# A change to a kernel

A Trainium2 kernel in Tile. Each change is traced through the code before it is run; then its result is given, and at the end why.

## The reference

~~~python
import numpy as np
import jax
import jax.numpy as jnp
from jax import lax
D_MODEL = 1024
BATCH = 1
SEQ = 1024
DEPTH = 2
HEAD_DIM = 64
N_MIXERS = 2
A_Q_HEADS = 16
A_KV_HEADS = 4
A_HALF_WINDOW = 128
B_GROUPS = ((128, 1), (512, 4), (2048, 16))
B_Q_HEADS = 8
B_KV_HEADS = 2
D_FF = -(-8 * D_MODEL // (3 * 256)) * 256
A_QKV = (A_Q_HEADS + 2 * A_KV_HEADS) * HEAD_DIM
B_QKV = len(B_GROUPS) * (B_Q_HEADS + 2 * B_KV_HEADS) * HEAD_DIM
A_OUT = A_Q_HEADS * HEAD_DIM
B_OUT = B_Q_HEADS * HEAD_DIM
N_A_LAYERS = (DEPTH + 1) // 2
N_B_LAYERS = DEPTH // 2
RMS_EPS = 1e-6
NEG = -1e30
kernel_name = "hybrid_window_dilated_alibi_encoder"
def rmsnorm(x, g):
    xf = x.astype(jnp.float32)
    y = xf * lax.rsqrt(jnp.mean(xf * xf, axis=-1, keepdims=True) + RMS_EPS)
    return (y * g.astype(jnp.float32)).astype(x.dtype)
def alibi_slopes(n):
    return jnp.asarray(2.0 ** (-8.0 * np.arange(1, n + 1) / n), dtype=jnp.float32)
def banded_attention(q, k, v, half_window, slopes, dist_scale, sink=None):
    n, L, hkv, g, dh = q.shape
    blk = half_window
    nb = -(-L // blk)
    lp = nb * blk
    qb = jnp.pad(q, ((0, 0), (0, lp - L), (0, 0), (0, 0), (0, 0))).reshape(n, nb, blk, hkv, g, dh)
    pad_kv = ((0, 0), (blk, lp - L + blk), (0, 0), (0, 0))
    kb = jnp.pad(k, pad_kv).reshape(n, nb + 2, blk, hkv, dh)
    vb = jnp.pad(v, pad_kv).reshape(n, nb + 2, blk, hkv, dh)
    kw = jnp.concatenate([kb[:, :-2], kb[:, 1:-1], kb[:, 2:]], axis=2)
    vw = jnp.concatenate([vb[:, :-2], vb[:, 1:-1], vb[:, 2:]], axis=2)
    rel = jnp.arange(3 * blk)[None, :] - blk - jnp.arange(blk)[:, None]
    kpos = jnp.arange(nb)[:, None] * blk - blk + jnp.arange(3 * blk)[None, :]
    mask = (jnp.abs(rel) <= half_window)[None] & ((kpos >= 0) & (kpos < L))[:, None, :]
    dist = (dist_scale * jnp.abs(rel)).astype(jnp.float32)
    bias = -slopes.astype(jnp.float32)[:, :, None, None] * dist
    s = jnp.einsum('nbqhgd,nbkhd->nbhgqk', qb, kw,
                   preferred_element_type=jnp.float32) * (dh ** -0.5) + bias
    s = jnp.where(mask[None, :, None, None], s, NEG)
    m = s.max(axis=-1)
    if sink is not None:
        sk = sink.astype(jnp.float32)[:, :, None]
        m = jnp.maximum(m, sk)
    p = jnp.exp(s - m[..., None])
    l = p.sum(axis=-1)
    if sink is not None:
        l = l + jnp.exp(sk - m)
    o = jnp.einsum('nbhgqk,nbkhd->nbqhgd', p, vw.astype(jnp.float32))
    o = o / jnp.moveaxis(l, -1, 2)[..., None]
    lse = jnp.moveaxis(m + jnp.log(l), -1, 2)
    o = o.reshape(n, lp, hkv, g, dh)[:, :L].astype(q.dtype)
    lse = lse.reshape(n, lp, hkv, g)[:, :L]
    return o, lse
def to_strided(t, dil):
    b, s = t.shape[:2]
    rest = t.shape[2:]
    t = t.reshape(b, s // dil, dil, *rest)
    return jnp.moveaxis(t, 2, 1).reshape(b * dil, s // dil, *rest)
def from_strided(t, b, dil):
    l = t.shape[1]
    rest = t.shape[2:]
    t = t.reshape(b, dil, l, *rest)
    return jnp.moveaxis(t, 1, 2).reshape(b, l * dil, *rest)
def windowed_gqa(h, w_in, w_out, sink):
    b, s, _ = h.shape
    gq = A_Q_HEADS // A_KV_HEADS
    dq, dk = A_Q_HEADS * HEAD_DIM, A_KV_HEADS * HEAD_DIM
    qkv = h @ w_in
    q = qkv[..., :dq].reshape(b, s, A_KV_HEADS, gq, HEAD_DIM)
    k = qkv[..., dq:dq + dk].reshape(b, s, A_KV_HEADS, HEAD_DIM)
    v = qkv[..., dq + dk:].reshape(b, s, A_KV_HEADS, HEAD_DIM)
    slopes = alibi_slopes(A_Q_HEADS).reshape(A_KV_HEADS, gq)
    o, _ = banded_attention(q, k, v, A_HALF_WINDOW, slopes, 1, sink.reshape(A_KV_HEADS, gq))
    return o.reshape(b, s, A_OUT) @ w_out
def dilated_attention(h, w_in, w_out):
    b, s, _ = h.shape
    ng = len(B_GROUPS)
    gq = B_Q_HEADS // B_KV_HEADS
    dq, dk = ng * B_Q_HEADS * HEAD_DIM, ng * B_KV_HEADS * HEAD_DIM
    qkv = h @ w_in
    q = qkv[..., :dq].reshape(b, s, ng, B_KV_HEADS, gq, HEAD_DIM)
    k = qkv[..., dq:dq + dk].reshape(b, s, ng, B_KV_HEADS, HEAD_DIM)
    v = qkv[..., dq + dk:].reshape(b, s, ng, B_KV_HEADS, HEAD_DIM)
    slopes = alibi_slopes(ng * B_Q_HEADS).reshape(ng, B_KV_HEADS, gq)
    outs, lses = [], []
    for gi, (window, dil) in enumerate(B_GROUPS):
        half = window // (2 * dil)
        o, lse = banded_attention(to_strided(q[:, :, gi], dil), to_strided(k[:, :, gi], dil),
                                  to_strided(v[:, :, gi], dil), half, slopes[gi], dil)
        outs.append(from_strided(o, b, dil))
        lses.append(from_strided(lse, b, dil))
    alpha = jax.nn.softmax(jnp.stack(lses), axis=0)
    o = jnp.einsum('nbshg,nbshgd->bshgd', alpha,
                   jnp.stack(outs).astype(jnp.float32)).astype(h.dtype)
    return o.reshape(b, s, B_OUT) @ w_out
def swiglu(h, w_in, w_out):
    gu = h @ w_in
    gate, up = jnp.split(gu, 2, axis=-1)
    return (jax.nn.silu(gate) * up) @ w_out
def setup_inputs(seed: int = 0) -> dict:
    key = jax.random.key(seed)
    ks = jax.random.split(key, 16)
    D = D_MODEL
    nrm = lambda k, shape, scale: jax.random.normal(k, shape, jnp.float32) * scale
    return {
        "x": nrm(ks[0], (BATCH, SEQ, D), 1.0),
        "c": nrm(ks[1], (BATCH, D), 1.0),
        "ada_w": nrm(ks[2], (DEPTH, D, 6 * D), 0.5 * D ** -0.5),
        "ada_b": nrm(ks[3], (DEPTH, 6 * D), 0.1),
        "norm_mix": 1.0 + nrm(ks[4], (DEPTH, D), 0.05),
        "norm_ffn": 1.0 + nrm(ks[5], (DEPTH, D), 0.05),
        "ffn_w_in": nrm(ks[6], (DEPTH, D, 2 * D_FF), D ** -0.5),
        "ffn_w_out": nrm(ks[7], (DEPTH, D_FF, D), D_FF ** -0.5),
        "a_w_in": nrm(ks[8], (N_A_LAYERS, D, A_QKV), D ** -0.5),
        "a_w_out": nrm(ks[9], (N_A_LAYERS, A_OUT, D), A_OUT ** -0.5),
        "a_sink": nrm(ks[10], (N_A_LAYERS, A_Q_HEADS), 0.5),
        "b_w_in": nrm(ks[11], (N_B_LAYERS, D, B_QKV), D ** -0.5),
        "b_w_out": nrm(ks[12], (N_B_LAYERS, B_OUT, D), B_OUT ** -0.5),
        "final_norm": 1.0 + nrm(ks[13], (D,), 0.05),
    }
def reference(x, c, ada_w, ada_b, norm_mix, norm_ffn, ffn_w_in, ffn_w_out,
              a_w_in, a_w_out, a_sink, b_w_in, b_w_out, final_norm):
    cond = jax.nn.silu(c)
    for i in range(DEPTH):
        mod = (cond @ ada_w[i] + ada_b[i])[:, None, :]
        sh1, sc1, g1, sh2, sc2, g2 = jnp.split(mod, 6, axis=-1)
        h = rmsnorm(x, norm_mix[i]) * (1 + sc1) + sh1
        j = i // N_MIXERS
        if i % N_MIXERS == 0:
            y = windowed_gqa(h, a_w_in[j], a_w_out[j], a_sink[j])
        else:
            y = dilated_attention(h, b_w_in[j], b_w_out[j])
        x = x + g1 * y
        h = rmsnorm(x, norm_ffn[i]) * (1 + sc2) + sh2
        x = x + g2 * swiglu(h, ffn_w_in[i], ffn_w_out[i])
    return rmsnorm(x, final_norm)
_drawn_inputs = setup_inputs
def setup_inputs(seed=0):
    import zlib
    import numpy as np
    out = dict(_drawn_inputs(seed))
    spreads = {}
    factors = {'norm_mix': 5.23, 'a_sink': 64.0}
    for name, (base, spread) in spreads.items():
        noise = np.random.default_rng([zlib.crc32(name.encode()), seed]).standard_normal(out[name].shape)
        drawn = base * np.exp(spread * noise) if base else spread * noise
        out[name] = jnp.asarray(drawn.astype(out[name].dtype))
    for name, factor in factors.items():
        out[name] = (out[name] * factor).astype(out[name].dtype)
    return out
~~~

## The kernel

This version passes the check below. Parts that the changes do not touch are left out, as marked.

~~~python
from collections import deque
from contextlib import ExitStack
import concourse.bass as bass
import concourse.tile as tile
from concourse import mybir
F = mybir.dt.float32
R = mybir.dt.float32r
I32 = mybir.dt.int32
AF = mybir.ActivationFunctionType
ALU = mybir.AluOpType
AX = mybir.AxisListType
P = 128
D = 1024
KT = D // P
T = 1024
HT = 512
# ... lines 17 to 23 left out
DIST = {"a": (0, 384), 0: (384, 256), 1: (640, 384), 2: (1024, 128)}
DIST_W = 1152
V_NM, V_NF, V_FN, V_C, V_AB = 0, 16, 32, 40, 48
# ... lines 27 to 38 stand in the diff
FFN_T2, FFN_SQ = 3, 2
LATER = (0, 0, 200, 0)
WAITS = (0, 2, 2, 1)
FIRST_D = tuple((d, 1) for d in range(8))
N_MAX = max(n for _, n in FIRST_D)
def f32(ap):
    return ap.bitcast(F)
def halves(t):
    return slice(t * HT, (t + 1) * HT)
def head_rows(par):
    return slice(64 * par, 64 * par + 64), slice(64 - 64 * par, 128 - 64 * par)
def run(steps):
    for _ in steps:
        pass
class Trunk:
# ... lines 54 to 62 stand in the diff
        return self.tc.tile_pool(name=name, bufs=1, space=bass.MemoryType.PSUM, reuse_waits="tile")
    def setup(self):
        nc, ctx, a = self.nc, self.ctx, self.a
# ... lines 66 to 72 stand in the diff
        c = self.const
        self.cst = c.tile([P, C_W], F, name="cst")
        self.vec = c.tile([P, V_W], F, name="vec")
        self.ones = c.tile([P, P], F, name="ones")
        self.cond = c.tile([P, KT], F, name="cond")
        self.mod = c.tile([P, 2, 48], F, name="mod")
# ... lines 79 to 81 left out
        nc.sync.dma_start(self.vec, a["vec"])
        nc.vector.memset(self.ones, 1.0)
        nc.scalar.activation(self.cond, self.vec[:, V_C:V_C + KT], AF.Silu)
# ... lines 85 to 89 left out
    def ada_columns(self, layer, acc, tr, pool, cols):
        nc = self.nc
        n = acc.shape[1] // P
        nc.vector.transpose(tr, acc)
        red = pool.tile([P, 4 * n], F, name="ada_r", tag="ada_r", bufs=2)
        nc.vector.tensor_reduce(red, tr.rearrange("p (b j) -> p b j", j=32), axis=AX.X, op=ALU.add)
        yield
        ps = self.norm_bank()
# ... lines 98 to 100 left out
        bias = self.vec[:, V_AB + 48 * layer:V_AB + 48 * layer + 48]
        nc.vector.tensor_tensor(self.mod[:, layer, cols], ps[:, 0:n], bias[:, cols], op=ALU.add)
    def ada_gain(self, layer, j, k0, k1):
# ... lines 104 to 114 stand in the diff
                s = self.cond[:, k:k + 1]
                if k == 0:
                    nc.vector.tensor_scalar(acc, w, s, None, op0=ALU.mult)
                else:
                    nc.vector.scalar_tensor_tensor(acc, w, s, acc, op0=ALU.mult, op1=ALU.add)
                if k == ADA_LATE:
                    run(rest)
                yield
            rest = self.ada_end(layer, c, acc, pool, bufs)
            next(rest)
# ... lines 125 to 137 stand in the diff
        raw = pool.tile([P, D], F, name="raw", tag="raw", bufs=n)
        self.nc.sync.dma_start(raw, src)
        self.split_w(w, raw)
        return w
    def fetch(self):
        key = self.plan.popleft()
# ... lines 144 to 146 left out
        self.ready.append((key, self.load_w(src, pool.tile([P, 2, D], R, name="w", tag="w", bufs=n))))
    def weight(self, *key):
        while len(self.ready) < len(self.wslots) and self.plan:
            self.fetch()
        got, w = self.ready.popleft()
        assert got == key, (got, key)
        return w
    def new_ssq(self, pool):
        return pool.tile([P, HT], F, name="ssq", tag="ssq", bufs=1)
# ... lines 156 to 164 left out
    def rms(self, ssq, pool, last=False, eng=None):
        nc = self.nc
        ps = self.norm_bank()
        for j in range(4):
            nc.tensor.matmul(ps[:, j:j + 1], lhsT=ssq[:, j * P:(j + 1) * P], rhs=self.ones[:, 0:1], start=True, stop=True)
        st = self.main.tile([P, 3, 4], F, name="st", tag="nst", bufs=2)
        v, y, t = st[:, 0], st[:, 1], st[:, 2]
        nc.scalar.activation(v, ps[:, 0:4], AF.Copy, bias=EPS, scale=1.0 / D)
        e = eng or nc.gpsimd
        e.tensor_scalar(y.bitcast(I32), v.bitcast(I32), -0.5, float(0x5F3759DF), op0=ALU.mult, op1=ALU.add)
        for _ in range(3):
            e.tensor_tensor(t, y, y, op=ALU.mult)
            if eng is nc.vector:
                e.scalar_tensor_tensor(t, t, -0.5, v, op0=ALU.mult, op1=ALU.mult)
                e.scalar_tensor_tensor(y, t, 1.5, y, op0=ALU.add, op1=ALU.mult)
            else:
                e.tensor_tensor(t, t, v, op=ALU.mult)
                e.tensor_scalar(t, t, -0.5, 1.5, op0=ALU.mult, op1=ALU.add)
                e.tensor_tensor(y, y, t, op=ALU.mult)
        dg = pool.tile([P, HT], F, name="dg", tag="t2", bufs=self.t2)
        for j in range(4):
            dj = dg[:, j * P:(j + 1) * P]
            if last:
                nc.scalar.activation(dj, self.ident, AF.Copy, scale=y[:, j:j + 1])
            else:
                nc.vector.tensor_scalar(dj, self.ident, y[:, j:j + 1], None, op0=ALU.mult)
        rb = self.norm_bank()
        nc.tensor.matmul(rb, lhsT=self.ones, rhs=dg, start=True, stop=True)
        return rb
    def htile(self, shape, dtype=R):
        return self.main.tile([P] + shape, dtype, name="h", tag="h", bufs=8)
    def modulate(self, x, k, rb, layer, j, pool, h):
        nc = self.nc
        sh = self.mod[:, layer, 24 * j + k:24 * j + k + 1]
        t = pool.tile([P, HT], F, name="ht", tag="t2", bufs=self.t2)
        nc.vector.scalar_tensor_tensor(t, x, self.gain[:, layer, j, k:k + 1], rb, op0=ALU.mult, op1=ALU.mult)
        nc.scalar.activation(h[0], t, AF.Identity, bias=sh)
        nc.vector.scalar_tensor_tensor(h[1], t, sh, f32(h[0]), op0=ALU.add, op1=ALU.subtract)
    def new_h(self):
        out = []
        for _ in range(KT // 2):
            h = self.htile([2, 2, HT])
            out += [(h[:, 0, 0], h[:, 0, 1]), (h[:, 1, 0], h[:, 1, 1])]
        return out
    def norm_half(self, xs, ssq, layer, j, pool, later=0):
        rb = self.rms(ssq, pool)
        h = self.new_h()
        with self.tc.high_priority(offset=-later):
            for k in range(KT):
                self.modulate(xs[k], k, rb, layer, j, pool, h[k])
        return h
    def acc3(self, ps, w, x, first, last):
        mm = self.nc.tensor.matmul
        mm(ps, lhsT=w[0], rhs=x[0], start=first, stop=False)
        mm(ps, lhsT=w[0], rhs=x[1], start=False, stop=False)
        mm(ps, lhsT=w[1], rhs=x[0], start=False, stop=last)
    def project_steps(self, ps, w, h, n=KT):
        wv = w.rearrange("p s (k f) -> p s k f", f=P)
        for k in range(n):
            if k:
                yield
# ... lines 226 to 234 stand in the diff
        gens = deque(g for g in (second, first) if g is not None)
        n = 0
        while gens:
            g = gens.popleft()
            try:
                next(g)
                gens.append(g)
            except StopIteration as e:
                if g is first:
                    got = e.value
# ... lines 245 to 247 left out
        return got
    def tick(self, at):
        u0, n0 = self.due[0]
        for u, n in self.due[1:]:
# ... lines 252 to 254 left out
            u0, n0 = u, n
        while self.fill and self.made < n0 - 1e-6:
            self.fill_step()
# ... lines 258 to 265 stand in the diff
                self.fill.popleft()
    def project_rows(self, ps, w, h, c):
        ws = [(v[:, 0, k], v[:, 1, k]) for v in w for k in range(v.shape[2])]
        for k in range(KT):
            self.acc3(ps, (h[k][0][:, c], h[k][1][:, c]), ws[k], k == 0, k == KT - 1)
    def residual(self, x, ps, layer, c, d):
        self.nc.vector.scalar_tensor_tensor(x, ps, self.mod[:, layer, c * 8 + d:c * 8 + d + 1], x, op0=ALU.mult, op1=ALU.add)
    def ffn_begin(self, layer, name, n_act, order):
        self.layer, self.n_act = layer, n_act
        self.fes = ExitStack()
        pools = {n: self.fes.enter_context(self.sb(n + "_" + name)) for n in order.split()}
        self.pool, praw, self.pact, self.pact2, self.paux, px0, self.pwo, px1 = (pools[n] for n in ("t2", "raw", "act", "act2", "aux", "x0", "wo", "x1"))
        self.psf = self.fes.enter_context(self.psum("psf_" + name))
# ... lines 279 to 285 stand in the diff
        self.acts, self.wos = {}, {}
        self.bg = None
# ... lines 288 to 296 stand in the diff
    def act_tile(self, f):
        if f not in self.acts:
            pool, n = (self.pact2, 1) if f % self.n_act == 3 else (self.pact, 3)
            self.acts[f] = pool.tile([P, 2, T], R, name="act", tag="act", bufs=n)
        return self.acts[f]
    def swiglu(self, f, t, gate, up):
        nc = self.nc
        act = self.act_tile(f)
        s = self.pool.tile([P, HT], F, name="silu", tag="t2", bufs=self.t2)
        nc.scalar.activation(s, gate, AF.Silu)
        u = self.pool.tile([P, HT], F, name="u", tag="t2", bufs=self.t2)
        nc.vector.tensor_tensor(u, s, up, op=ALU.mult)
        nc.scalar.activation(act[:, 0, halves(t)], u, AF.Copy)
        nc.vector.tensor_tensor(act[:, 1, halves(t)], u, f32(act[:, 0, halves(t)]), op=ALU.subtract)
# ... lines 311 to 315 left out
        for _ in range(KT):
# ... lines 317 to 319 left out
    def up_early(self, layer, spill):
        spill["up"] = {}
        yield from self.up_steps(layer, 0, spill["h"], spill["up"], 0)
# ... lines 323 to 338 left out
    def down(self, fs, finish=None):
        for t in range(2):
            ssq = self.new_ssq(self.pool) if finish else None
# ... lines 342 to 356 left out
    def ffn(self, early, finish):
        todo = []
# ... lines 359 to 367 left out
    def probs(self, psp, att, qs, kh, kl, rows, lo, hi, bias, sink, n, l, width, bufs):
# ... lines 369 to 380 left out
        if sink is not None:
            st = att.tile([P, 2, 4], F, name="st", tag="st", bufs=6)
# ... lines 383 to 397 left out
    def weigh(self, psp, att, pt, chunks, out, low, par):
        nc = self.nc
        own, other = head_rows(par)
        po = psp.tile([P, HT], F, name="ps_o", tag="o", bufs=2)
        todo = []
# ... lines 403 to 406 left out
        for i, (col, v, keys) in enumerate(chunks):
# ... lines 408 to 415 left out
            yield
            if i > 1:
                weigh_chunk()
        for _ in range(WAITS[len(chunks)]):
            yield
        while todo:
            weigh_chunk()
            if todo and len(chunks) < 3:
                yield
        pv = po.rearrange("p (g q) -> p g q", q=P)
        nc.scalar.activation(low, pv[own], AF.Copy)
        nc.vector.tensor_tensor(out, pv[other], low, op=ALU.add)
    def stack_q(self, ps, par, out, view=lambda ap: ap):
# ... lines 429 to 435 stand in the diff
            b = pool.tile([P, 384], F, name="bias", tag="bias", bufs=bufs)
            self.nc.gpsimd.tensor_scalar(b[:, 0:dist.shape[1]], dist, -s, None, op0=ALU.mult)
            bs.append(b)
        return bs
    def out_spill(self, t, d, ps, layer, x_src, x_dst, ssq, pool):
        nc = self.nc
        x = pool.tile([P, HT], F, name="xst", tag="t2", bufs=self.t2)
        nc.sync.dma_start(x, x_src[d, :, halves(t)])
# ... lines 444 to 457 stand in the diff
        att = self.att = self.kqv.enter_context(self.sb("att_a"))
        self.kh = [att.tile([P, T], R, name=f"kh{i}") for i in range(4)]
        self.kl = [att.tile([P, T], R, name=f"kl{i}") for i in range(2)]
        self.vt = att.tile([P, 8, 4, P], R, name="vt")
        self.q = {}
        self.plan.extend(("a_w_q", 1, g) for g in range(4) if 6 + g >= N_FIRST)
# ... lines 464 to 469 left out
        self.plan_up(0, *range(NF))
        if 1 in self.layers:
# ... lines 472 to 479 stand in the diff
                    nc.sync.dma_start(xs[t][i][:, k:k + 2], a["x"][4 * i + k:4 * i + k + 2, :, halves(t)].rearrange("k p q -> p k q"))
            def tiles(t):
                return [xs[t][k // 4][:, k % 4] for k in range(KT)]
            self.norm_bank = lambda: psp.tile([P, HT], F, name="ps_n", tag="n")
# ... lines 484 to 496 stand in the diff
                for i in range(n):
                    w = self.htile([2 * D], F)
                    nc.sync.dma_start(w, a[f"ada_w0_{d0}"][:, 2 * i * D:2 * (i + 1) * D])
# ... lines 500 to 506 stand in the diff
                load_ada(*c)
            for ci, (d0, n) in enumerate(FIRST_D):
                ws = wss[ci]
                if ci + 2 < len(FIRST_D):
# ... lines 511 to 517 stand in the diff
                        nc.vector.tensor_scalar(acc, w, s, None, op0=ALU.mult)
                    elif k < N_DVE:
                        nc.vector.scalar_tensor_tensor(acc, w, s, acc, op0=ALU.mult, op1=ALU.add)
                    else:
                        nc.scalar.activation(acc2 if k == N_DVE else pr, w, AF.Copy, scale=s)
                        if k > N_DVE:
                            nc.gpsimd.tensor_tensor(acc2, acc2, pr, op=ALU.add)
                accs = [acc, acc2] if N_DVE < KT else [acc]
                pa = psp.tile([P, HT], F, name="ps_ada", tag="ada")
                for j in range(2 * n):
                    for ac in accs:
                        nc.tensor.matmul(pa[:, j:j + 1], lhsT=ac[:, j * P:(j + 1) * P], rhs=self.ones[:, 0:1], start=ac is acc, stop=ac is accs[-1])
# ... lines 530 to 543 left out
            with self.tc.issue_after(self.loaded):
                for _ in range(2):
                    self.fetch()
                load_x(1, 1)
            for k in range(KT):
                self.square(tiles(1)[k], k, ssq1, st)
            h.append(self.norm_half(tiles(1), ssq1, 0, 0, st))
            for i in range(2, N_FIRST):
                self.q_out_a((i - 2) // 4, (i - 2) % 4, 0, pss[i])
        return h
    def k_out_a(self, j, t, ps):
        nc = self.nc
        for par in range(2):
            own, other = head_rows(par)
# ... lines 558 to 564 stand in the diff
            self.stack_q(ps, par, o)
            self.q[(p, g, par, t)] = o
    def layer_a(self, h, x_src):
        nc, a, sb = self.nc, self.a, self.sb
        self.t2, self.sq = 4, ("t2", 4)
# ... lines 570 to 576 stand in the diff
        x_mid = self.dram.tile([KT, P, HT], F, name="x_mid_a")
        def k_tile(j, t):
            ps = self.bank()
            self.project(ps, self.weight("a_w_k", j), h[t])
            self.k_out_a(j, t, ps)
        def v_tile(w, tb):
            ps = self.bank()[:, 0:256]
# ... lines 584 to 617 stand in the diff
        dist = wk.tile([P, 384], F, name="dist")
        nc.sync.dma_start(dist, a["dist"][:, 0:384])
        def first(hd, b, bias):
            p, par, t = hd // 2, hd % 2, b // 4
            lo, hi = (0 if b > 0 else P), (384 if b < 7 else 256)
            k0 = (b - 1) * P
            own, _ = head_rows(par)
            c = slice((b % 4) * P, (b % 4) * P + P)
            ml = wk.tile([P, 2, 4], F, name="ml", tag="ml", bufs=6)
            return self.probs(psp, wk, [q[(p, g, par, t)][:, c] for g in range(4)], kh[hd][:, k0 + lo:k0 + hi], kl[p][own, k0 + lo:k0 + hi],
                              own, lo, hi, bias, [self.sink[:, s, 4 * hd:4 * hd + 4] for s in range(2)], ml[:, 0], ml[:, 1], 384, (1, 11))
        def second(hd, b, pt, oT):
            p, par = hd // 2, hd % 2
            own, other = head_rows(par)
            cs = [c for c in range(3) if 0 <= b - 1 + c <= 7]
            os = wk.tile([P, HT], F, name="os", tag="t2", bufs=self.t2)
            osv = os.rearrange("p (g q) -> p g q", q=P)
            yield from self.weigh(psp, wk, pt, [(c * P, vt[:, b - 1 + c, hd], P) for c in cs], osv[own], osv[other], par)
            osv = osv[own]
            c = slice((b % 4) * P, (b % 4) * P + P)
            nc.scalar.activation(oT[p][0][own, :, c], osv, AF.Copy)
            nc.gpsimd.tensor_tensor(oT[p][1][own, :, c], osv, f32(oT[p][0][own, :, c]), op=ALU.subtract)
        def out_proj(ps, d, oT):
            return self.project_steps(ps, self.weight("a_w_out", d), [(oT[k // 4][0][:, k % 4], oT[k // 4][1][:, k % 4]) for k in range(KT)])
        spill = {}
        def out_0(d):
            ps = self.bank()
# ... lines 645 to 660 stand in the diff
            pend.append((hd, b, pt, oTs[t]))
        while self.fill:
            self.fill_step()
        while pend:
            run(second(*pend.popleft()))
        es.close()
        self.kqv.close()
        self.ffn_begin(layer, "a", 3, ORDER_A)
        self.hf[0] = spill["h"]
        self.swiglu(0, 0, *(spill["up"][gu, 0] for gu in range(2)))
        for k in range(KT):
            nc.sync.dma_start(self.xs[0][k], x_mid[k])
        self.ffn_more()
        ssq = self.new_ssq(self.pool)
# ... lines 675 to 697 left out
    def layer_b(self, h, x_src):
        nc, a, sb = self.nc, self.a, self.sb
        layer = 1
        dram = self.dram
        vd = dram.tile([T, 3, 2, P], F, name="vd")
        qd = dram.tile([3, 4, 2, P, T], F, name="qd")
        od = [None, dram.tile([P, 4, T], F, name="od1"), dram.tile([P, 4, 2, HT], F, name="od2")]
        sd = [[dram.tile([2, 64, 64], F, name=f"sd{t}_{i}") for i in range(3)] for t in range(2)]
# ... lines 706 to 712 stand in the diff
        self.raw = deque([(self.main, 1), (kp, 1)])
        stats = [kp.tile([P, 2, 8, 2, 4], F, name=f"stat{i}") for i in range(3)]
        dist = {}
# ... lines 716 to 720 left out
        def view(gi):
            if gi == 0:
                return lambda ap: ap
            return lambda ap: ap.rearrange("p (i r) -> p r i", r=(0, 4, 16)[gi])
# ... lines 725 to 730 left out
        def k_tile(gi, t):
            if gi not in ks:
                ks[gi] = ([kp.tile([P, T], R, name="kh", tag="kh", bufs=4) for _ in range(2)], kp.tile([P, T], R, name="kl", tag="kl", bufs=2))
            kh, kl = ks[gi]
            ps = self.bank()
            yield from self.project_steps(ps, self.weight("b_w_k", gi), h[t])
            for par in range(2):
                own, other = head_rows(par)
# ... lines 739 to 742 left out
        def v_tile(w, tb, pool):
            ps = self.bank()[:, 0:384]
            self.project_rows(ps, w, h[tb // 4], slice((tb % 4) * P, (tb % 4) * P + P))
            pv = ps.rearrange("p (h d) -> p h d", d=64)
            vs = pool.tile([P, 6, P], R, name="vs", tag="vs", bufs=2)
            nc.scalar.activation(vs[:, :, 0:64], pv, AF.Copy)
            nc.vector.tensor_tensor(vs[:, :, 64:128], pv, f32(vs[:, :, 0:64]), op=ALU.subtract)
            nc.sync.dma_start(vd[tb * P:(tb + 1) * P].rearrange("p g h d -> p (g h) d"), f32(vs))
        def q_tile(gi, g, t):
            ps = self.bank()
            yield from self.project_steps(ps, self.weight("b_w_q", gi, g), h[t])
            for par in range(2):
                o = kp.tile([P, HT], R, name="qo", tag="qo", bufs=3)
# ... lines 756 to 778 stand in the diff
            v = wk.tile([P, 8, P], R, name="v", tag="v", bufs=2)
            src = vd[:, gi, kv]
            if gi == 0:
# ... lines 782 to 791 left out
        def first(gi, kv, u, q2, bias, v):
            own, _ = head_rows(kv)
            kh, kl = ks[gi]
            lo, hi, k0, bo = 0, 256, 0, 0
            if gi == 0:
                lo, hi = (64 if u == 0 else 0), (192 if u == 7 else 256)
                k0 = u * P - 64
                chunks = [(lo, v[:, u], P - lo), (P, v[:, (u + 1) % 8], hi - P)]
            elif gi == 1:
# ... lines 801 to 803 left out
                chunks = [(lo, v[:, u // 2 * 2], P), (lo + P, v[:, u // 2 * 2 + 1], 64)]
            else:
                hi, k0 = P, u * P
                chunks = [(0, v[:, u], P)]
# ... lines 808 to 814 left out
        def second(gi, kv, u, pt, chunks):
            own, other = head_rows(kv)
# ... lines 817 to 873 left out
        def out_load(t, i):
            if t == 0:
                x = self.htile([2, 2, HT], F)
                got = [x[:, 0], x[:, 1]]
            else:
                got = [tile2(wk, *c) for c in (("q2", 2), ("pp", 3))[i:i + 1] * 2]
# ... lines 880 to 886 left out
        def combine_load(t, i):
            got = out_load(t, i)
# ... lines 889 to 901 left out
                s, w2, w3 = (wk.tile([P, HT], F, name=n, tag="t2", bufs=self.t2) for n in ("s", "w2", "w3"))
# ... lines 903 to 916 left out
        spill = {}
        def out_0(d):
            ps = self.bank()
            yield from out_proj(ps, d, oTs[0])
            if d == 0:
                spill["ssq"] = self.new_ssq(wk)
                spill["x"] = []
                for i in range(2):
                    x = self.htile([4, HT], F)
                    nc.sync.dma_start(x, x_src[4 * i:4 * i + 4, :, halves(0)].rearrange("k p q -> p k q"))
                    spill["x"] += [x[:, k] for k in range(4)]
            self.residual(spill["x"][d], ps, layer, 2, d)
            self.square(spill["x"][d], d, spill["ssq"], wk)
            if d == KT - 1:
                spill["h"] = self.norm_half(spill["x"], spill["ssq"], layer, 1, wk)
        o1 = [wk.tile([P, 4, HT], F, name=f"o1_{t}") for t in range(2)]
# ... lines 933 to 946 stand in the diff
                if gi == 2:
                    for j in range(2):
                        for t in range(2):
# ... lines 950 to 954 left out
            if i in (0, 8) or i >= 16 and i % 4 == 0:
                bias = self.bias_tiles(wk, dist[gi], SLOPE_B[8 * gi + 4 * kv:8 * gi + 4 * kv + 4], 5)
                v = v_load(gi, kv, i // 32)
            pend.append((gi, kv, u) + self.weave(i, first(gi, kv, u, q2, bias, v), second(*pend.popleft()) if len(pend) > 1 else None))
# ... lines 959 to 975 left out
        got = [combine_load(1, 0)]
# ... lines 977 to 990 left out
        ssq = self.new_ssq(self.pool)
        for d in range(KT):
# ... lines 993 to 995 left out
            nc.sync.dma_start(x, x_src[d, :, halves(1)])
            self.residual(x, ps, layer, 2, d)
            self.square(x, d, ssq, self.pool)
        self.hf[1] = self.norm_half(self.xs[1], ssq, layer, 1, self.pool)
        self.up(3, (0,))
        return 4
    def run(self):
        nc, a = self.nc, self.a
        self.setup()
        if self.layers[0] == 0:
            h = self.start()
        else:
# ... lines 1008 to 1016 stand in the diff
            def finish(t, ssq):
                if last:
                    rbs.append(self.rms(ssq, self.pool, True))
                    if t == 0:
                        return
                    for t, rb in enumerate(rbs):
                        with self.tc.issue_after(self.summed):
                            for k in range(KT):
                                x = self.xs[t][k]
                                nc.vector.scalar_tensor_tensor(x, x, self.vec[:, V_FN + k:V_FN + k + 1], rb, op0=ALU.mult, op1=ALU.mult)
                                nc.sync.dma_start(self.out[k, :, halves(t)], x)
                else:
                    h.append(self.norm_half(self.xs[t], ssq, self.layers[n + 1], 0, self.pool, LATER[t]))
                    for k in range(KT):
                        nc.sync.dma_start(x_src[k, :, halves(t)], self.xs[t][k])
            self.bg = None if last else self.ada_steps(self.layers[n + 1], (1, 0, 2, 3, 4, 5), self.paux)
            self.ffn(early, finish)
            self.fes.close()
    def start_plain(self):
# ... lines 1036 to 1039 left out
        with self.sb("startp") as st:
            run(self.ada_steps(1, range(6), st))
            for t in range(2):
                ssq = self.new_ssq(st)
# ... lines 1044 to 1062 left out
def _arrays(np, i):
    c = np.ascontiguousarray
    def cols(w, idx):
# ... lines 1066 to 1113 left out
~~~

## The check

Each version is built for the chip and then run in the instruction-level simulator with its race detector on. The run must end, and the outputs must be finite and agree with the reference within bounds. A version can fail by a data race, a semaphore race, a deadlock, NaN or inf, wrong values, a read of memory that it has not written, or a refusal by the build. The simulator fills memory that was never written with NaN and refuses most reads of bytes that still belong to an earlier tile. Tile gives a tile its slot at its first write; tiles of one tag take their slots in the order in which the code first writes them, while other ready work may be reordered; a deadlock over slots is found when the kernel is built.

## Change 1, to the kernel above

~~~diff
--- before.py
+++ after.py
@@ -27,12 +27,17 @@
 V_W = 144
 N_FIRST = 6
 ADA_LATE = 1
+PRE_PE = True
+PRE_BUFS = 4, 1
+PRE = (2,) * 14
+PRE_LAG = 9
 N_DVE = 5
 A_BUFS = 2
 RAW1 = 3
-FILL_A = ((0, 0), (3, 0), (18, 64), (29, 128), (32, 136))
-FILL_B = ((0, 32), (16, 64), (24, 96), (32, 136), (39, 160), (43, 192), (47, 200))
-LOOK = 2
+FILL_A = ((0, 4), (0.5, 4), (1, 5), (3, 6), (18, 64), (31, 122), (32, 136))
+FILL_B = ((0, 36), (18, 76), (19, 82), (20, 88), (22, 98), (33, 137), (43, 166), (43.5, 184), (50, 200))
+BANKS_B = "to"
+LOOK_A, LOOK_B = 1, 6
 EARLY_A = 3
 ORDER_A = "x0 raw act act2 wo aux t2 x1"
 ORDER_B = "t2 raw act act2 aux x0 wo x1"
@@ -54,9 +59,9 @@
     def __init__(self, ctx, tc, a, out, layers=(0, 1)):
         self.tc, self.nc, self.a, self.out, self.layers = tc, tc.nc, a, out, layers
         self.ctx = ctx
-        self.w_low = self.nc.gpsimd
         self.t2, self.sq = 3, ("t2", 3)
         self.plan, self.ready = deque(), deque()
+        self.ada_pe = False
     def sb(self, name):
         return self.tc.tile_pool(name=name, bufs=1, reuse_waits="tile")
     def psum(self, name):
@@ -66,7 +71,7 @@
         self.const = ctx.enter_context(self.sb("const"))
         self.main = ctx.enter_context(self.sb("main"))
         self.psn = ctx.enter_context(self.psum("psn"))
-        self.banks = deque([(self.psn, 2)])
+        self.banks = deque([(self.psn, "d", 2)])
         self.wslots = deque([(self.main, 2)])
         self.norm_bank = self.bank
         self.dram = ctx.enter_context(self.tc.tile_pool(name="dram", bufs=1, space=bass.MemoryType.DRAM))
@@ -104,11 +109,11 @@
         off = (V_NF if j else V_NM) + 8 * layer
         self.nc.vector.scalar_tensor_tensor(self.gain[:, layer, j, k0:k1], self.mod[:, layer, 24 * j + 8 + k0:24 * j + 8 + k1], 1.0,
                                             self.vec[:, off + k0:off + k1], op0=ALU.add, op1=ALU.mult)
-    def ada_steps(self, layer, chunks, pool, bufs=2):
+    def ada_steps(self, layer, chunks, pool, bufs=2, abufs=1):
         nc = self.nc
         rest = iter(())
         for c in chunks:
-            acc = pool.tile([P, D], F, name="ada_acc", tag="ada_acc", bufs=1)
+            acc = pool.tile([P, D], F, name="ada_acc", tag="ada_acc", bufs=abufs)
             for k in range(KT):
                 w = pool.tile([P, D], F, name="ada_w", tag="ada_w", bufs=bufs)
                 nc.sync.dma_start(w, self.a["ada_w"][layer, k * P:(k + 1) * P, c * D:(c + 1) * D])
@@ -125,13 +130,23 @@
             yield
         run(rest)
     def ada_end(self, layer, c, acc, pool, bufs):
+        if self.ada_pe:
+            yield
+            ps = self.norm_bank()
+            for j in range(KT):
+                self.nc.tensor.matmul(ps[:, j:j + 1], lhsT=acc[:, j * P:(j + 1) * P], rhs=self.ones[:, 0:1], start=True, stop=True)
+            cols = slice(8 * c, 8 * c + 8)
+            self.nc.vector.tensor_tensor(self.mod[:, layer, cols], ps[:, 0:KT], self.vec[:, V_AB + 48 * layer:V_AB + 48 * layer + 48][:, cols], op=ALU.add)
+            if c in (1, 4):
+                self.ada_gain(layer, c // 3, 0, KT)
+            return
         tr = pool.tile([P, D], F, name="ada_t", tag="ada_w", bufs=bufs)
         yield from self.ada_columns(layer, acc, tr, pool, slice(8 * c, 8 * c + 8))
         if c in (1, 4):
             self.ada_gain(layer, c // 3, 0, KT)
     def split_w(self, w, raw):
         self.nc.scalar.activation(w[:, 0], raw, AF.Copy)
-        self.w_low.tensor_tensor(w[:, 1], raw, f32(w[:, 0]), op=ALU.subtract)
+        self.nc.gpsimd.tensor_tensor(w[:, 1], raw, f32(w[:, 0]), op=ALU.subtract)
     def load_w(self, src, w):
         pool, n = self.raw[0]
         self.raw.rotate(1)
@@ -226,9 +241,11 @@
             self.acc3(ps, (wv[:, 0, k], wv[:, 1, k]), h[k], k == 0, k == n - 1)
     def project(self, ps, w, h):
         run(self.project_steps(ps, w, h))
-    def fill_start(self, steps, due):
-        self.fill, self.due, self.made, self.marks = deque(steps), due, 0, []
-        while self.made < due[0][1]:
+    def fill_start(self, steps, due, look):
+        self.fill, self.due, self.look, self.made, self.marks = deque(steps), due, look, 0, []
+        self.fill_until(due[0][1])
+    def fill_until(self, n):
+        while self.made < n:
             self.fill_step()
     def weave(self, unit, first, second):
         got = None
@@ -258,8 +275,8 @@
     def fill_step(self):
         self.made += 1
         with ExitStack() as es:
-            if len(self.marks) > LOOK:
-                es.enter_context(self.tc.issue_after(self.marks[-1 - LOOK]))
+            if len(self.marks) > self.look:
+                es.enter_context(self.tc.issue_after(self.marks[-1 - self.look]))
             try:
                 next(self.fill[0])
             except StopIteration:
@@ -279,7 +296,7 @@
         self.t2, self.sq = FFN_T2, ("sq", FFN_SQ)
         self.raw = deque([(self.main, 1), (praw, 1)])
         self.wslots = deque([(self.main, 2)])
-        self.banks = deque([(self.psf, 6)])
+        self.banks = deque([(self.psf, "d", 6)])
         self.norm_bank = lambda: self.psn.tile([P, HT], F, name="ps_d", tag="d", bufs=2)
         self.xs = [[pool.tile([P, HT], F, name=f"x{t}_{k}") for k in range(KT)] for t, pool in enumerate((px0, px1))]
         self.hf = [None, None]
@@ -288,9 +305,9 @@
     def ffn_more(self):
         self.wslots = deque([(self.main, 2)] * 2 + [(self.paux, 1)])
     def bank(self):
-        pool, n = self.banks[0]
+        pool, tag, n = self.banks[0]
         self.banks.rotate(-1)
-        return pool.tile([P, HT], F, name="ps_d", tag="d", bufs=n)
+        return pool.tile([P, HT], F, name="ps_d", tag=tag, bufs=n)
     def step(self):
         if self.bg is not None:
             next(self.bg, None)
@@ -429,7 +446,7 @@
         nc = self.nc
         own, other = head_rows(par)
         nc.scalar.activation(out[own], view(ps[own]), AF.Copy, scale=0.125)
-        nc.vector.scalar_tensor_tensor(out[other], view(ps[own]), 0.125, f32(out[own]), op0=ALU.mult, op1=ALU.subtract)
+        self.evac = nc.vector.scalar_tensor_tensor(out[other], view(ps[own]), 0.125, f32(out[own]), op0=ALU.mult, op1=ALU.subtract).ins
     def bias_tiles(self, pool, dist, slopes, bufs):
         bs = []
         for s in slopes:
@@ -444,14 +461,9 @@
         self.residual(x, ps, layer, 2, d)
         nc.sync.dma_start(x_dst[d], x)
         self.square(x, d, ssq, pool)
-    def spilled_h(self, x_src, ssq, layer, pool):
-        rb = self.rms(ssq, pool)
-        h = self.new_h()
-        for k in range(KT):
-            x = pool.tile([P, HT], F, name="xst", tag="t2", bufs=self.t2)
-            self.nc.sync.dma_start(x, x_src[k])
-            self.modulate(x, k, rb, layer, 1, pool, h[k])
-        return h
+        got = self.att.tile([P, HT], F, name="xm", tag="q", bufs=16)
+        nc.sync.dma_start(got, x_dst[d])
+        return got
     def start(self):
         nc, a = self.nc, self.a
         self.kqv = ExitStack()
@@ -472,8 +484,9 @@
             self.plan_b()
         self.raw2_es = ExitStack()
         self.raw2 = self.raw2_es.enter_context(self.sb("raw2"))
-        with self.sb("start") as st, self.psum("ps_start") as psp:
+        with self.sb("start") as st, self.sb("first") as sf, self.psum("ps_start") as psp:
             xs = [[], []]
+            ssq1 = st.tile([P, HT], F, name="ssq1")
             def load_x(t, i):
                 xs[t].append(self.htile([4, HT], F) if (t, i) == (1, 0) else st.tile([P, 4, HT], F, name="xs", tag="xs", bufs=2))
                 for k in range(0, 4, 2):
@@ -484,13 +497,12 @@
             for i in range(2):
                 load_x(0, i)
             self.setup_late()
-            ssq = self.new_ssq(st)
+            ssq = self.new_ssq(sf)
             for k in range(KT):
                 self.square(tiles(0)[k], k, ssq, st)
             rb = self.rms(ssq, st, eng=nc.vector)
             pss = [self.bank() for _ in range(2)] + [psp.tile([P, HT], F, name=f"ps{i}") for i in range(N_FIRST - 2)]
             h = [self.new_h()]
-            ssq1 = st.tile([P, HT], F, name="ssq1")
             wss, raws = [], []
             def load_ada(d0, n):
                 ws = []
@@ -500,7 +512,7 @@
                     ws += [w[:, c:c + 2 * P * n] for c in range(0, 2 * D, 2 * P * n)]
                 wss.append(ws)
                 for d in range(d0, d0 + n):
-                    raw = st.tile([P, N_FIRST * P], F, name="raw1", tag="raw1", bufs=RAW1)
+                    raw = sf.tile([P, N_FIRST * P], F, name="raw1", tag="raw1", bufs=RAW1)
                     raws.append(raw)
                     self.loaded = nc.sync.dma_start(raw, a["a_w_first"][d]).ins
             for c in FIRST_D[:2]:
@@ -511,7 +523,7 @@
                     load_ada(*FIRST_D[ci + 2])
                 if ci + 3 == len(FIRST_D):
                     load_x(1, 0)
-                acc, acc2, pr = (st.tile([P, 2 * P * N_MAX], F, name="acc0", tag=tag, bufs=A_BUFS)[:, 0:2 * P * n] for tag in ("acc0", "acc1", "acc2"))
+                acc, acc2, pr = (sf.tile([P, 2 * P * N_MAX], F, name="acc0", tag=tag, bufs=A_BUFS)[:, 0:2 * P * n] for tag in ("acc0", "acc1", "acc2"))
                 for k in range(KT):
                     w, s = ws[k], self.cond[:, k:k + 1]
                     if k == 0:
@@ -558,7 +570,7 @@
             hd = self.kh[2 * j + par]
             nc.scalar.activation(hd[own, halves(t)], ps[own], AF.Copy)
             nc.scalar.activation(hd[other, halves(t)], ps[own], AF.Copy)
-            nc.vector.tensor_tensor(self.kl[j][own, halves(t)], ps[own], f32(hd[own, halves(t)]), op=ALU.subtract)
+            self.evac = nc.vector.tensor_tensor(self.kl[j][own, halves(t)], ps[own], f32(hd[own, halves(t)]), op=ALU.subtract).ins
     def q_out_a(self, p, g, t, ps):
         for par in range(2):
             o = self.att.tile([P, HT], R, name="q", tag="q", bufs=16)
@@ -570,7 +582,7 @@
         layer = 0
         es = ExitStack()
         psp = es.enter_context(self.psum("psa"))
-        self.banks = deque([(self.psn, 2)])
+        self.banks = deque([(self.psn, "d", 2)])
         self.wslots = deque([(self.main, 2)])
         self.norm_bank = self.bank
         kh, kl, vt, q = self.kh, self.kl, self.vt, self.q
@@ -584,34 +596,42 @@
             self.project_rows(ps, w, h[tb // 4], slice((tb % 4) * P, (tb % 4) * P + P))
             pv = ps.rearrange("p (h d) -> p h d", d=64)
             nc.scalar.activation(vt[:, tb, :, 0:64], pv, AF.Copy)
-            nc.vector.tensor_tensor(vt[:, tb, :, 64:128], pv, f32(vt[:, tb, :, 0:64]), op=ALU.subtract)
+            self.evac = nc.vector.tensor_tensor(vt[:, tb, :, 64:128], pv, f32(vt[:, tb, :, 0:64]), op=ALU.subtract).ins
         def q_tile(p, g, t):
             ps = self.bank()
             yield from self.project_steps(ps, self.weight("a_w_q", p, g), h[t])
             self.q_out_a(p, g, t, ps)
-        with self.raw2_es, sb("pre") as pre:
+        with self.raw2_es, sb("pre_w") as prew, sb("pre") as pre:
             self.norm_bank = lambda: psp.tile([P, HT], F, name="ps_n", tag="o", bufs=2)
-            bg = self.ada_steps(0, (2, 3, 4), pre, 4)
-            def step(n):
-                for _ in range(n):
-                    next(bg, None)
+            bg = self.ada_steps(0, (2, 3, 4), pre, *PRE_BUFS)
+            self.ada_pe = PRE_PE
+            w = prew.tile([P, 3, KT, 256], R, name="wv")[:, 0:2]
+            todo = deque(PRE)
+            done = []
+            def step():
+                done.append(self.evac)
+                with ExitStack() as s:
+                    if len(done) > PRE_LAG:
+                        s.enter_context(self.tc.issue_after(done[-1 - PRE_LAG]))
+                    for _ in range(todo.popleft()):
+                        next(bg, None)
             for g in range(4):
                 if 2 + 4 + g >= N_FIRST:
                     run(q_tile(1, g, 0))
-                    step(2)
-            w = pre.tile([P, 2, KT, 256], R, name="wv")
+                    step()
             for i in range(2):
                 self.load_w(a["a_w_v"][i], w[:, :, 4 * i:4 * i + 4].rearrange("p s k f -> p s (k f)"))
             for tb in range(4):
                 v_tile([w], tb)
-                step(2)
+                step()
             for j in range(2):
                 k_tile(j, 1)
-                step(2)
+                step()
             for tb in range(4, 8):
                 v_tile([w], tb)
-                step(2)
-            step(99)
+                step()
+            run(bg)
+        self.ada_pe = False
         self.norm_bank = self.bank
         wk = es.enter_context(sb("work_a"))
         self.raw = deque([(self.main, 1)])
@@ -645,16 +665,19 @@
             yield from out_proj(ps, d, oTs[0])
             if d == 0:
                 spill["ssq"] = self.new_ssq(wk)
-            self.out_spill(0, d, ps, layer, x_src, x_mid, spill["ssq"], wk)
+                spill["x"] = []
+            spill["x"].append(self.out_spill(0, d, ps, layer, x_src, x_mid, spill["ssq"], wk))
             if d == KT - 1:
-                spill["h"] = self.spilled_h(x_mid, spill["ssq"], layer, wk)
+                spill["h"] = self.norm_half(spill["x"], spill["ssq"], layer, 1, wk)
         oTs = []
-        self.fill_start([q_tile(p, g, 1) for p in range(2) for g in range(4)] + [out_0(d) for d in range(KT)] + [self.up_early(layer, spill)], FILL_A)
+        self.fill_start([q_tile(p, g, 1) for p in range(2) for g in range(4)] + [out_0(d) for d in range(KT)] + [self.up_early(layer, spill)], FILL_A, LOOK_A)
         units = [(t, hd, b) for t in range(2) for hd in range(4) for b in range(4 * t, 4 * t + 4)]
         pend = deque()
         for i, (t, hd, b) in enumerate(units):
             if i % 16 == 0:
                 oTs.append([[self.htile([4, HT]) for _ in range(2)] for _ in range(2)])
+            if i in (16, 24):
+                self.fill_until(32 * (i // 8 - 1))
             if b % 4 == 0:
                 bias = self.bias_tiles(wk, dist, SLOPE_A[4 * hd:4 * hd + 4], 6)
             pt = self.weave(i, first(hd, b, bias), second(*pend.popleft()) if len(pend) > 1 else None)
@@ -706,7 +729,7 @@
         ad = [[dram.tile([8, HT], F, name=f"ad{t}_{i}") for i in range(3)] for t in range(2)]
         es = ExitStack()
         psp = es.enter_context(self.psum("psb"))
-        self.banks = deque([(self.psn, 2)])
+        self.banks = deque([(self.psn, "d", 2)])
         self.wslots = deque([(self.main, 2)])
         self.norm_bank = self.bank
         kp = es.enter_context(sb("att_b"))
@@ -756,23 +779,25 @@
                 n = (1, 4, 16)[gi]
                 self.stack_q(ps, par, o if gi == 0 else o.rearrange("p (r i) -> p r i", r=n), view(gi))
                 nc.sync.dma_start(qd[gi, g, par, :, halves(t)], f32(o))
-        self.w_low = nc.vector
+        self.banks += [(psp, tag, 2) for tag in BANKS_B]
         with sb("pre_b") as pre:
-            raws = [pre.tile([P, 768], F, name="rawv", tag="rawv", bufs=2) for _ in range(4)]
+            raws = [pre.tile([P, 768], F, name="rawv", tag="rawv", bufs=4) for _ in range(4)]
             w = []
             for t in range(2):
                 run(k_tile(2, t))
+                if t == 0:
+                    for g in range(4):
+                        nc.sync.dma_start(raws[g], a["b_w_v"][g])
                 for g in range(4):
                     run(q_tile(2, g, t))
                     if t == 0:
                         w.append(pre.tile([P, 2, 768], R, name=f"wv{g}"))
-                        nc.sync.dma_start(raws[g], a["b_w_v"][g])
                         self.split_w(w[g], raws[g])
                 if t == 0:
                     w = [x.rearrange("p s (k f) -> p s k f", f=384) for x in w]
                 for tb in range(4 * t, 4 * t + 4):
                     v_tile(w, tb, pre)
-        self.w_low = nc.gpsimd
+        self.banks = deque([(self.psn, "d", 2)])
         self.t2, self.sq = 3, ("t2", 3)
         wk = es.enter_context(sb("work_b"))
         def v_load(gi, kv, t):
@@ -933,14 +958,16 @@
         oTs = [None, None]
         steps = [k_tile(1, t) for t in range(2)] + [q_tile(gi, g, 0) for gi in (1, 0) for g in range(4)]
         steps += [k_tile(0, t) for t in range(2)] + [q_tile(gi, g, 1) for gi in (1, 0) for g in range(4)]
-        self.fill_start(steps + [out_0(d) for d in range(KT)] + [self.up_early(layer, spill)], FILL_B)
+        self.fill_start(steps + [out_0(d) for d in range(KT)] + [self.up_early(layer, spill)], FILL_B, LOOK_B)
         units = [(2, kv, u) for kv in range(2) for u in range(8)]
         for t in range(2):
             units += [(1, kv, 2 * r + t) for kv in range(2) for r in range(4)]
             units += [(0, kv, u) for kv in range(2) for u in range(4 * t, 4 * t + 4)]
+        need = {16: 48, 24: 96, 32: 128, 40: 160}
         pend = deque()
         got = {}
         for i, (gi, kv, u) in enumerate(units):
+            self.fill_until(need.get(i, 0))
             if i % 2 == 0:
                 q2 = wk.tile([P, 4, 256], R, name="q2", tag="q2", bufs=2)
                 src = qd[gi, :, kv].rearrange("g p c -> p g c")
@@ -1008,9 +1035,7 @@
             h = self.start_plain()
         x_src = a["x"]
         for n, layer in enumerate(self.layers):
-            self.w_low = nc.gpsimd
             early = (self.layer_a if layer == 0 else self.layer_b)(h, x_src)
-            self.w_low = nc.vector
             last = n == len(self.layers) - 1
             h, rbs = [], []
             x_src = None if last else self.dram.tile([KT, P, T], F, name="xd")
~~~

### Trace

1. Hunks in order.
- Constants: `PRE_PE`, `PRE_BUFS = 4, 1`, `PRE` (14 twos), `PRE_LAG = 9`, new `FILL_A`/`FILL_B`, `BANKS_B`, `LOOK_A`/`LOOK_B`.
- `w_low` removed, `ada_pe` added. `banks` entries become (pool, tag, n).
- `ada_steps` gains `abufs`; `ada_end` gains a matmul route.
- `split_w` is fixed to gpsimd.
- `fill_start` takes `look`; `fill_until` is new.
- `stack_q`, `k_out_a` and `v_tile` record `self.evac`.
- `out_spill` returns tile `xm`, tag "q", 16 slots of `att`; `spilled_h` is gone.
- Start: pool "first" holds `ssq`, `raw1`, `acc0..2`; `ssq1` is created earlier.
- Pre-phase of A: `prew` holds `wv` as `[P, 3, KT, 256]`, of which 0:2 is used; steps run under `issue_after`.
- B: two extra bank tags in the pre-phase, `rawv` with 4 slots, and a `need` table.

2. Does `PRE` run out or leave work behind? With `N_FIRST = 6`, `2 + 4 + g >= 6` holds for all four g, giving 4 calls. Then come 4 for v, 2 for k and 4 for v: 14, the length of `PRE`. By `run(bg)` the generator is finished, before `self.ada_pe = False`, so the last `rest` ends while `ada_pe` is true and `norm_bank` is still the psp lambda.

3. Is `self.evac` set before the first `step()`? `q_tile(1,0,0)` goes through `q_out_a` to `stack_q`, which sets it. `done[-1 - PRE_LAG]` is first used when `len(done)` is 10: index -10, the first entry. Every edge goes from a new Vector instruction to an older evacuation, which depends on projections, PSUM and ScalarE's copy of the high half, not on the steps held behind it, so no cycle arises.

4. Is the matmul sum right? `acc[p, :]` is the sum over k of `cond[p,k]*w[k*128+p, :]`. `lhsT=acc[:, j*P:(j+1)*P]` with `rhs=ones[:, 0:1]` gives column j, partition m, the sum over p of `acc[p, j*128+m]`. That is the layout that `mod` needs: cols 8c..8c+7, bias sliced alike. All eight matmuls use `start=True` in one bank. The Trainium skill's PSUM page says such a flag clears bits and not data, and every column is a complete group, so earlier columns survive. `ps[:, 0:KT]` is fully written. The Vector add has one PSUM input, and its result goes to SBUF.

5. Does one `ada_acc` slot deadlock? In the old route `next(rest)` already transposed acc. Now it stops at the bare `yield`, so in code order the new acc is written at k=0 and k=1, and only then does `run(rest)` read the old acc. The new acc's first write must wait for the old acc's eight matmuls, which come later in the text. Do those matmuls need the new acc? Their inputs are the old acc and `ones`; their output is a "o" bank whose earlier holder is read by a Vector add that does not touch the new acc. `issue_after` constrains only the engine of `evac`, Vector, and the matmuls are on TensorE. The matmuls are ready work and may go first; then the slot is released. Two tiles of the tag are still first written in code order. The wait is real but not circular: it costs time only.

6. Does the pre-phase of A fit? att: kh 16 KiB + kl 8 + vt 16 + q 32 = 72 KiB. main: h 64, w 16, raw 4, `nst` about 0.1: 84.1 KiB. `wv` 24, `ada_w` 16 and `ada_acc` 4 make 44 KiB. Sum 200.1 KiB, plus const (vec 576 B, ones 512, mod 384, cst) and raw2. The widths of cst and raw2 stand in left-out lines. With raw2 at one 4 KiB tile and const near 2.5 KiB the total is near 207 of about 208 KiB, so an exact total cannot be formed. The 24 KiB of `prew` equals what "start" holds in printed terms: xs 16, ssq1 2, t2 6. "first" holds raw1 9, accs 6, ssq 2 = 17 KiB. The padding looks like a layout match. It stays a residual risk.

7. Are the `xm` tiles safe in tag "q"? t=0 has 16 q tiles and t=1 another 16. q t=1 tiles finish at fill steps 8..64; `FILL_A` reaches 24 at u = 3 + 15*18/58 = 7.66, with slots of head 0 free after unit 3 and of head 1 after unit 7. A late evacuation holds one "d" bank, on which no unit's score matmul depends. `xm` d=0 comes at step 72, u = 19.8, when (0,g,0,1), read by units 16..19, is freeing four slots; d=4 is at step 104, u = 27, after units 20..23 freed four more. All 16 t=1 q tiles precede `xm`. Size is 2 KiB for both.

8. Who writes `xm`? `dma_start(got, x_dst[d])` follows `dma_start(x_dst[d], x)` over the same DRAM tile; Tile tracks that read after write and waits for completion. `norm_half` reads all eight at d=7, before `self.kqv.close()`. Its arguments match `spilled_h`: layer, j=1, and a default `later` of 0. Four "h" slots come from `oTs[0]`, whose last read is `out_0(7)`.

9. `fill_until` in A: i=16 gives 32*(2-1)=32, the p=0 tiles; i=24 gives 64, the p=1 tiles. Both are what `q[(p,g,par,1)]` needs. Does `out_0(0)` start too early? Step 65 needs u > 18; `second` of unit 15 is popped at i=17. The order is right.

10. B: k(1) 16 steps, q(1,g,0) to 48, q(0,g,0) to 80, k(0) to 96, q(1,g,1) to 128, q(0,g,1) to 160. The table {16:48, 24:96, 32:128, 40:160} matches each unit group's first need. It runs before the `q2` load. Step 161 comes at u = 33 + 10*24/29 = 41.3, later than the old 39.1, so `oTs[0]` is set no later relative to it. "kh" has 4 slots: gi=2 and gi=1, then gi=0 at step 88, u = 20, after unit 15's reads. `LOOK_B` 6 only loosens an edge, and `LOOK_A` 1 points to an earlier mark still.

11. B banks: (psn,"d",2), (psp,"t",2), (psp,"o",2) rotate. `weigh` uses "o" with bufs=2; the line allocating "t" is left out. psn 2 leaves 6 banks for psb. Every tile is `[P, HT]` F, one bank. `banks` is reset after pre_b. All `self.banks` deque assignments printed carry three fields, as `bank()` unpacks.

12. `rawv` x4: 12 KiB + wv 24 + vs 6 = 42 KiB, before work_b opens, with kp about 38.5 and main 84: ample. Each raw is loaded before `split_w`. GpSimd's subtract reads SBUF only, so it is legal.

13. "first" pool: raw1, accs and ssq are used only inside the with block; `ssq1` and the `xs` tiles other than `xs[1][0]`, an `htile`, stay in `st`. No name is read before it is set.

14. Weighing: no printed line yields a race, a stale read or a wrong number. The riskiest new access is the new `ada_acc` write ahead of the old acc's matmuls, closed by those matmuls needing only old acc, `ones` and a free "o" bank. The second is the `xm` reload, closed by the tracked `x_dst[d]` store. The space of the pre-phase remains the main doubt. The version is expected to pass.

Verdict before the run: it passes the check (chance of passing: 80 in 100).

### Result

The version passed the check.

## Why change 1 passed

A near version produced NaN or inf:

~~~text
NonfiniteError: qd_9260 has 32768 nan elements, 25%
~~~

From that version to this one:

~~~diff
--- before.py
+++ after.py
@@ -36,5 +36,5 @@
 RAW1 = 3
 FILL_A = ((0, 4), (0.5, 4), (1, 5), (3, 6), (18, 64), (31, 122), (32, 136))
-FILL_B = ((0, 30), (18, 76), (22, 96), (33, 136), (43, 160), (43.5, 202))
+FILL_B = ((0, 36), (18, 76), (19, 82), (20, 88), (22, 98), (33, 137), (43, 166), (43.5, 184), (50, 200))
 BANKS_B = "to"
 LOOK_A, LOOK_B = 1, 6
@@ -244,5 +244,7 @@
     def fill_start(self, steps, due, look):
         self.fill, self.due, self.look, self.made, self.marks = deque(steps), due, look, 0, []
-        while self.made < due[0][1]:
+        self.fill_until(due[0][1])
+    def fill_until(self, n):
+        while self.made < n:
             self.fill_step()
     def weave(self, unit, first, second):
@@ -675,4 +677,6 @@
             if i % 16 == 0:
                 oTs.append([[self.htile([4, HT]) for _ in range(2)] for _ in range(2)])
+            if i in (16, 24):
+                self.fill_until(32 * (i // 8 - 1))
             if b % 4 == 0:
                 bias = self.bias_tiles(wk, dist, SLOPE_A[4 * hd:4 * hd + 4], 6)
@@ -960,7 +964,9 @@
             units += [(1, kv, 2 * r + t) for kv in range(2) for r in range(4)]
             units += [(0, kv, u) for kv in range(2) for u in range(4 * t, 4 * t + 4)]
+        need = {16: 48, 24: 96, 32: 128, 40: 160}
         pend = deque()
         got = {}
         for i, (gi, kv, u) in enumerate(units):
+            self.fill_until(need.get(i, 0))
             if i % 2 == 0:
                 q2 = wk.tile([P, 4, 256], R, name="q2", tag="q2", bufs=2)
~~~

The place most easily broken is the `q2` load at unit 40, the first (gi 0, t 1) unit. It reads `qd[gi, :, kv]`, whose four g parts are stored by fill steps. Each k or q tile takes 8 steps, so `q_tile(0, 3, 1)` stores its part at step 160. Unit 39's pacing can only work towards the due value at u = 40.

In the near version that is 136 + 24*7/10 = 152.8, short of 160. The load was therefore issued with g = 3 absent. One part of four is 25%, and 32768 is a quarter of 128*4*256, the size of `q2`. The message names `qd` but not the unit; unit 40 is the likely one, being the only group boundary that comes out short.

The new `FILL_B` alone would still be short: 137 + 29*7/10 = 157.3. `self.fill_until(need.get(i, 0))` with `40: 160` runs the missing steps before the load is written. The other entries already hold by pace: about 71.6 against 48, 105 against 96, 133.5 against 128. The earlier passing kernel was protected by `(39, 160)`.

The deciding rule comes from the code and the message: Tile orders a read after writes already traced, and cannot order it after a store that the text issues later.

On a chip. No chip run of this version is shown, and a pass in the simulator leaves that open.

The trace in hindsight. The forecast was right. Step 10 decided it: it matched `{16:48, 24:96, 32:128, 40:160}` to each group's first need and placed the call before the `q2` load. It did not compute that `FILL_B` gives only 157.3 at unit 40, so the call is essential there, and step 14 ranked `ada_acc` and `xm` above it. One remark in step 10 is false if read as a comparison. Going from `LOOK` 2 to `LOOK_A` 1 moves the mark from `marks[-3]` to `marks[-2]`, a later one, so that edge is tightened. It still points to an instruction already traced, and the pass shows that no cycle follows here. The conclusions of the other steps hold. Step 6 rested on left-out widths of `cst` and `raw2`, and step 11 on the unprinted allocation of tag "t"; the pass settles both space doubts for the build. It also settles that the single `ada_acc` slot gives no deadlock at build.

To carry over. When a schedule table paces producer steps written between consumers, compute the steps made before each consumer group's first load and compare them with the step that stores its last part; where they fall short, raise the table or put a floor such as `fill_until` before that load.
